# A change to a kernel

A Trainium2 kernel in Tile. Each change is traced through the code before it is run; then its result is given, and at the end why.

## The inputs

From the reference program:

~~~python
D_MODEL = 1024
BATCH = 1
SEQ = 512
DEPTH = 1
DEC_BATCH = 8
DEC_SEQ = 4
PAST_LEN = 2048
PAGE_SIZE = 128
MIX_W = D_MODEL
ATT_W = MIX_W // 2
HG_W = MIX_W - ATT_W
ATT_DH = 64
ATT_H = ATT_W // ATT_DH
DIL_PATTERNS = ((128, 1), (512, 4), (2048, 16))
MAX_WINDOW = 2048
Q_BLOCK = 128
HG_DK = 128
HG_H = HG_W // HG_DK
HG_DV = HG_W // HG_H
HG_CHUNK = 64
N_MEM = 256
X_H = 4
X_DH = 128
X_W = X_H * X_DH
D_FF = 2816
CONV_W = 3
EPS = 1e-6
IN_COLS = 3 * ATT_W + 4 * HG_W
IN_SPLITS = (ATT_W, 2 * ATT_W, 3 * ATT_W, 3 * ATT_W + HG_W, 3 * ATT_W + 2 * HG_W, 3 * ATT_W + 3 * HG_W)
kernel_name = 'hymba_hgrn2_dilated_decoder_step'
_drawn_inputs = setup_inputs
def setup_inputs(seed: int = 0) -> dict:
    key = jax.random.key(seed)
    ks = iter(jax.random.split(key, 40))
    nrm = lambda shape, scale=1.0: jax.random.normal(next(ks), shape, jnp.float32) * scale
    gain = lambda shape: 1.0 + 0.02 * jax.random.normal(next(ks), shape, jnp.float32)
    win_buf = min(MAX_WINDOW, PAST_LEN)
    return {
        'x_prompt': nrm((BATCH, SEQ, D_MODEL)),
        'x_sample': nrm((DEC_BATCH, DEC_SEQ, D_MODEL)),
        'cache_win_k': nrm((DEPTH, DEC_BATCH, win_buf, ATT_H, ATT_DH)),
        'cache_win_v': nrm((DEPTH, DEC_BATCH, win_buf, ATT_H, ATT_DH)),
        'state_hgrn': nrm((DEPTH, DEC_BATCH, HG_H, HG_DK, HG_DV), 0.1),
        'state_ffn_conv': nrm((DEPTH, DEC_BATCH, CONV_W - 1, D_FF)),
        'cache_mem_k': nrm((DEPTH, DEC_BATCH, N_MEM, X_H, X_DH)),
        'cache_mem_v': nrm((DEPTH, DEC_BATCH, N_MEM, X_H, X_DH)),
        'mem_prompt': nrm((BATCH, N_MEM, D_MODEL)),
        'hg_lb_logits': nrm((DEPTH + 1, HG_W)),
        'norm_mix': gain((DEPTH, D_MODEL)),
        'w_in': nrm((DEPTH, D_MODEL, IN_COLS), D_MODEL ** -0.5),
        'att_out_norm': gain((DEPTH, ATT_W)),
        'hg_out_norm': gain((DEPTH, HG_W)),
        'w_out': nrm((DEPTH, MIX_W, D_MODEL), MIX_W ** -0.5),
        'norm_cross': gain((DEPTH, D_MODEL)),
        'norm_mem': gain((DEPTH, D_MODEL)),
        'w_cq': nrm((DEPTH, D_MODEL, X_W), D_MODEL ** -0.5),
        'w_ck': nrm((DEPTH, D_MODEL, X_W), D_MODEL ** -0.5),
        'w_cv': nrm((DEPTH, D_MODEL, X_W), D_MODEL ** -0.5),
        'w_co': nrm((DEPTH, X_W, D_MODEL), X_W ** -0.5),
        'norm_ffn': gain((DEPTH, D_MODEL)),
        'w_gate': nrm((DEPTH, D_MODEL, D_FF), D_MODEL ** -0.5),
        'w_up': nrm((DEPTH, D_MODEL, D_FF), D_MODEL ** -0.5),
        'conv_w': nrm((DEPTH, CONV_W, D_FF), CONV_W ** -0.5),
        'conv_b': nrm((DEPTH, D_FF), 0.01),
        'w_down': nrm((DEPTH, D_FF, D_MODEL), D_FF ** -0.5),
        'norm_final': gain((D_MODEL,)),
    }
def setup_inputs(seed=0):
    import zlib
    import numpy as np
    out = dict(_drawn_inputs(seed))
    spreads = {}
    factors = {'att_out_norm': 4.812,
     'hg_out_norm': 8.0,
     'norm_cross': 8.0,
     'norm_mem': 2.866,
     'norm_ffn': 7.433,
     'conv_b': 34.638,
     'norm_final': 30.057}
    for name, (base, spread) in spreads.items():
        noise = np.random.default_rng([zlib.crc32(name.encode()), seed]).standard_normal(out[name].shape)
        drawn = base * np.exp(spread * noise) if base else spread * noise
        out[name] = __import__('jax').numpy.asarray(drawn.astype(out[name].dtype))
    for name, factor in factors.items():
        out[name] = (out[name] * factor).astype(out[name].dtype)
    return out
~~~

## The kernel

This version passes the check below. Parts that the changes do not touch are left out, as marked.

~~~python
import math
from contextlib import ExitStack, contextmanager
import numpy as np
import concourse.bass as bass
import concourse.tile as tile
from concourse import mybir
from concourse._compat import with_exitstack
F32 = mybir.dt.float32
F32R = mybir.dt.float32r
AF = mybir.ActivationFunctionType
ALU = mybir.AluOpType
AX = mybir.AxisListType
D = 1024
SEQ = 512
NB = 8
TS = 4
NS = NB * TS
N = SEQ + NS
# ... lines 19 to 40 left out
HT = N // 2
# ... lines 42 to 46 left out
ROWS = [16 * i + j for i in range(96) for j in range(TS)] + list(range(1536, 2048))
# ... lines 48 to 60 left out
WO_EARLY = 7
NCK = NR // 128
VEC_COLS = {}
CST_COLS = {}
def _span(table, name, n):
    at = sum(b - a for a, b in table.values())
    table[name] = (at, at + n)
for _n, _c in (("norm_mix", KT), ("norm_cross", KT), ("norm_mem", KT), ("norm_ffn", KT), ("norm_final", KT),
               ("att_out_norm", 4), ("hg_out_norm", 4), ("lb0", 4), ("lb1", 4), ("conv_w0", FT), ("conv_w1", FT),
               ("conv_w2", FT), ("conv_b", FT)):
    _span(VEC_COLS, _n, _c)
for _n, _c in (("ident", 128), ("ones", 128), ("blk64", 128), ("dbias", NR + 2 * NS),
               ("mask_a", 96), ("mask_b", 96), ("mask_s", 96), ("batch", 4), ("h8", 8), ("h4", 4), ("sel8", 16),
               ("sel4", 16), ("sel32", 32), ("own", 2)):
    _span(CST_COLS, _n, _c)
NHELD = max(b for _, b in CST_COLS.values())
_span(CST_COLS, "abias", NH * 512)
NVEC = max(b for _, b in VEC_COLS.values())
NCST = max(b for _, b in CST_COLS.values())
def _counts(d):
    d = np.asarray(d)
    return (((d >= 0) & (d <= 128)).astype(np.int64) + ((d >= 0) & (d <= 512) & (d % 4 == 0))
            + ((d >= 0) & (d <= 2048) & (d % 16 == 0)))
def _log_counts(d):
    c = _counts(d)
    return np.where(c > 0, np.log(np.maximum(c, 1)), NEG)
def _constants():
    c = np.zeros((128, NCST), np.float32)
    def put(name, a):
        lo, hi = CST_COLS[name]
        c[:a.shape[0], lo:hi] = a.reshape(a.shape[0], hi - lo)
    p = np.arange(128)
    put("ident", np.eye(128))
    put("ones", np.ones((128, 128)))
    put("blk64", (p[:, None] // 64 == p[None, :] // 64).astype(np.float32))
    dist = 384 + p[:, None] - np.arange(512)[None, :]
    slopes = 2.0 ** -(np.arange(NH) + 1.0)
    put("abias", np.stack([-m * dist + _log_counts(dist) for m in slopes], 1))
    h = (p % 32) // TS
    t = p % TS
    rows = np.array(ROWS)
    d = PAST + t[:, None] - rows[None, :]
    old = np.where(_counts(d) > 0, -slopes[h][:, None] * d + _log_counts(d), NEG)
    parts = [old]
    for g in range(2):
        b = g * 4 + p // 32
        col = np.arange(NS)
        dn = t[:, None] - (col % TS)[None, :]
        ok = (b[:, None] == (col // TS)[None, :]) & (_counts(dn) > 0)
        parts.append(np.where(ok, -slopes[h][:, None] * dn + _log_counts(dn), NEG))
    put("dbias", np.concatenate(parts, 1))
    s, u = p % 32, np.arange(32)
    def level(w):
        if w == 0:
            return s[:, None] == u[None, :]
        return ((s[:, None] // (2 * w) == u[None, :] // (2 * w)) & ((s[:, None] // w) % 2 == 0)
                & ((u[None, :] // w) % 2 == 1))
    put("mask_a", np.stack([level(w) for w in (4, 8, 16)], 1).astype(np.float32))
    put("mask_b", np.stack([level(w) for w in (0, 1, 2)], 1).astype(np.float32))
    put("mask_s", np.stack([level(w) for w in (0, 1, 2)], 1).astype(np.float32))
    put("batch", ((p[:64, None] % 32 // TS) == 4 * (p[:64, None] // 32) + np.arange(4)[None, :]).astype(np.float32))
    put("h8", (h[:, None] == np.arange(8)[None, :]).astype(np.float32))
    put("h4", (h[:, None] == np.arange(4)[None, :]).astype(np.float32))
    bt = (p // 32) * TS + t
    put("sel8", (bt[:, None] == np.arange(16)[None, :]).astype(np.float32))
    put("sel32", (p[:, None] % 32 == np.arange(32)[None, :]).astype(np.float32))
    put("own", ((p[:, None] % 32) // TS == 4 * np.arange(2)[None, :] + p[:, None] // 32).astype(np.float32))
    put("sel4", ((bt[:, None] == np.arange(16)[None, :]) & (h[:, None] < 4)).astype(np.float32))
    return c
class Sides:
    def __init__(self):
        self.live = []
    def add(self, gen):
        self.live.append(gen)
        return gen
    def pump(self):
        for g in list(self.live):
            if next(g, self) is self:
# ... lines 139 to 142 left out
class Job:
    def __init__(self, fn, deps, main, lead):
        self.fn, self.main, self.lead, self.told = fn, main, lead, False
        self.deps = [d for d in deps if d is not None]
# ... lines 147 to 193 left out
        self.engine, self.number, self.main = engine, number, main
        self.calls, self.length, self.lag, self.bytes, self.port, self.codes = [], 0.0, 0.2, 0, False, 0
        self.work, self.mode, self.left_in = 0.0, None, None
        self.deps, self.users, self.tiles = set(), [], set()
        self.gate, self.lead, self.after = None, None, set()
# ... lines 199 to 206 left out
class Tape:
# ... lines 208 to 219 left out
        for name, engine in (("tensor", "PE"), ("scalar", "ACT"), ("vector", "DVE"), ("gpsimd", "POOL"), ("sync", "SP")):
            setattr(self, name, _Engine(self, engine, getattr(nc, name)))
    def tile(self, pool, shape, dt, **kw):
        t = pool.tile(shape, dt, **kw)
        name = t.tensor.name if hasattr(t, "tensor") else t[:, 0:1].tensor.name
        self.widths[name] = int(np.prod(shape[1:]))
# ... lines 226 to 240 left out
    def put(self, engine, call, outs, ins, length, lag=None, size=0, port=False, codes=0, work=0.0, mode=None):
        main = self.in_main and engine == "PE"
        cur = self.cur
        if not (cur is not None and cur.engine == engine and cur.main == main and (engine == "PE" or self.joined)):
# ... lines 245 to 248 left out
            if self.gate_at is not None:
# ... lines 250 to 264 left out
        if mode is not None:
            cur.length += self.SWITCH * (cur.mode is not None and cur.left_in != mode)
            cur.mode, cur.left_in = cur.mode or mode, mode
        cur.port |= port
        if lag is not None:
            cur.lag = lag
        for ap, write in [(a, False) for a in ins] + [(a, True) for a in outs]:
            at = self.area(ap)
            if at is None:
# ... lines 274 to 282 left out
            for other in found:
                step, w, q0, q1, have = other
                if step is not cur and (write or w) and q0 < p1 and p0 < q1 and have & bits:
# ... lines 286 to 290 left out
            if write and engine == "PE":
                if name in self.writer and self.writer[name] is not cur:
# ... lines 293 to 304 left out
    def mark(self, attr):
# ... lines 306 to 315 left out
    def main(self):
        return self.mark("in_main")
    def together(self):
        return self.mark("joined")
    def as_written(self):
        return self.mark("kept")
    def due(self):
        for s in self.steps:
            s.users = []
            ready = max([d.soon + d.takes() for d in s.deps] + [0.0])
            if s.gate is not None:
# ... lines 327 to 330 left out
            else:
                s.begin = s.soon + (self.SLACK if s.lead is None else 100.0)
# ... lines 333 to 343 left out
    def run(self):
# ... lines 345 to 350 left out
        for _ in range(self.ROUNDS):
            done = self.order()
            end = max(s.end for s in done if s.engine == "PE") + self.cold if done else None
            if done and (best is None or end < best[0]):
# ... lines 355 to 362 left out
    def order(self):
# ... lines 364 to 384 left out
        now, clock, bus, todo, done, burst, first = 0.0, [0.0, 0.0], 0.0, len(self.steps), [], False, None
# ... lines 386 to 393 left out
        def held_back(s, after=0):
# ... lines 395 to 414 left out
        ran, cold, mode = [], [0.0, -10.0], (128, 128)
# ... lines 416 to 498 left out
        while todo:
# ... lines 500 to 511 left out
            if free["PE"] <= now + 1e-9:
# ... lines 513 to 518 left out
                if side and first is None:
                    first = now
                even = [s for s in side if s.mode == s.left_in == mode == (128, 128)]
                if side and (burst or even or not main or sum(s.length for s in side) >= self.BURST
                             or now - first > self.PATIENCE
# ... lines 524 to 527 left out
                    else:
                        burst, first = True, None
# ... lines 530 to 547 left out
class _Engine:
    def __init__(self, tape, name, real):
        self.tape, self.name, self.real = tape, name, real
    def __getattr__(self, method):
        call = getattr(self.real, method)
        tape, engine = self.tape, self.name
        def take(*args, **kw):
# ... lines 555 to 557 left out
            outs = [a for a in [kw.get("out", args[0] if args else None), kw.get("accum_out")] if hasattr(a, "ap")]
# ... lines 559 to 561 left out
            if method == "dma_start":
                size = 4 * int(np.prod(outs[0].shape))
                return tape.put(engine, lambda: call(*args, **kw), outs, ins, 0.1, 0.3, size)
            if engine == "PE":
                n, m, k = int(np.prod(args[2].shape[1:])), outs[0].shape[0], args[1].shape[0]
# ... lines 567 to 591 left out
            return tape.put(engine, lambda: call(*args, **kw), outs, ins, length, lag, size, port, codes, work, mode)
        return take
@with_exitstack
def tile_decoder_step(ctx: ExitStack, tc: tile.TileContext, xT, memT, kwT, vw, s0, conv_in, mkT, mv, vecs, cst,
# ... lines 596 to 598 left out
    one = ctx.enter_context(tc.tile_pool(name="one", bufs=1))
# ... lines 600 to 605 left out
    def A(name, shape=None, dt=F32):
        return tape.tile(act, shape or [128, FW], dt, tag="a", name=name, bufs=NA)
# ... lines 608 to 610 left out
        return tape.tile(one, [128, n], F32, tag=f"small{n}", name=name, bufs=16)
# ... lines 612 to 628 left out
    sums = tape.tile(one, [128, mid - 128], F32R, name="sums")
# ... lines 630 to 634 left out
    def C(name):
        lo, hi = CST_COLS[name]
        if hi <= 128:
            return cs[:, lo:hi]
        return sums[:, lo - 128:hi - 128].bitcast(F32) if hi <= mid else cs2[:, lo - mid:hi - mid]
# ... lines 640 to 654 left out
    class Weights:
# ... lines 656 to 691 left out
        def take_pair(self, name):
# ... lines 693 to 701 left out
            found = {"A11": top[0:4], "A12": top[4:8]}
# ... lines 703 to 761 left out
    def passes(ps, w, xs, n0, n, order, first=True, last=True):
        for at, i in enumerate(order):
            (hi, lo), (xh, xl) = w[i], xs[i]
            for j, (a, b) in enumerate(((hi, xh), (hi, xl), (lo, xh))):
                nc.tensor.matmul(ps[:, :n], a, b[:, n0:n0 + n], start=(first and at == 0 and j == 0),
# ... lines 767 to 769 left out
        ps = PD(f"ps_{name}_{n0}")
# ... lines 771 to 778 left out
    def dense_by_half(xs, count, name, evac, after=None):
        held = []
        for c, cut in enumerate(CUTS):
# ... lines 782 to 785 left out
            for m in range(count if after is not None else 0):
# ... lines 787 to 796 left out
    def exact(src, name, c0, c1, of=None):
        hi, lo = (A(f"{p}_{name}_{c0}", [128, FW], F32R) for p in ("rh", "rl"))
        nc.scalar.activation(hi[:, c0:c1], src[:, c0:c1] if of is None else of, AF.Copy if of is None else AF.Square)
        nc.vector.tensor_tensor(lo[:, c0:c1], src[:, c0:c1], hi[:, c0:c1].bitcast(F32), op=ALU.subtract)
        return hi, lo
    def rsqrt_rows(acc, c0, c1, mat, width, r, name, rest=None):
        for n0, m in ((c0, c1 - c0),) if c1 - c0 <= 512 else CUTS:
            ps = (PX if rest is None else PDEC)(f"psr_{name}_{n0}")
            parts = acc if isinstance(acc, tuple) else (acc,)
            for i, part in enumerate(parts):
                nc.tensor.matmul(ps[:, :m], mat if len(parts) == 1 else mat_r(mat), part[:, n0:n0 + m], start=i == 0,
                                 stop=rest is None and i == len(parts) - 1)
            if rest is not None:
# ... lines 810 to 817 left out
        def add(self, src, n0=0, adder=None, apart=False):
# ... lines 819 to 833 left out
    r_mix, mix_acc = A("r_mix"), A("acc_mix")
    def x_load(i, c0, c1):
        nc.sync.dma_start(xin[i][:, c0:c1], xT[128 * i:128 * i + 128, c0:c1])
    first = [A(f"h{n}0") for n in "fqg"]
# ... lines 838 to 863 left out
    with tape.as_written():
# ... lines 865 to 912 left out
        for n0, n in CUTS:
            ps = PD(f"psr_mix_{n0}")
            with tape.main():
                nc.tensor.matmul(ps[:, :n], C("ones"), mix_acc[:, n0:n0 + n], start=True, stop=True)
            nc.scalar.activation(r_mix[:, n0:n0 + n], ps[:, :n], AF.Ln, bias=eps, scale=1.0 / D)
            nc.scalar.activation(r_mix[:, n0:n0 + n], r_mix[:, n0:n0 + n], AF.Exp, scale=-0.5)
# ... lines 919 to 932 left out
    def proj_evac(out, scale, ps, n0, n):
        if scale is None:
            nc.vector.tensor_tensor(out[:, n0:n0 + n], ps[:, :n], r_mix[:, n0:n0 + n], op=ALU.mult)
        else:
            nc.vector.scalar_tensor_tensor(out[:, n0:n0 + n], ps[:, :n], scale, r_mix[:, n0:n0 + n],
                                           op0=ALU.mult, op1=ALU.mult)
    for t in range(3):
        for c, (n0, n) in enumerate(CUTS):
            proj_evac(first[t], None, banks[t][c], n0, n)
    mix_blocks = {}
    def make_blocks():
        for j, name in enumerate(("B11", "B21", "B12", "B22")):
            c0 = HT * (j // 2)
            mix_blocks[name] = [tuple(t[:, c0:c0 + HT] for t in xs[4 * (j % 2) + k]) for k in range(4)]
        for k in range(KT):
            nc.scalar.activation(xin[k][:, :N], xin[k][:, :N], AF.Copy, scale=V("norm_mix", k))
        for kp in range(2):
# ... lines 950 to 955 left out
                                      (u_, x_, b11, ALU.subtract), (v_, b21, u_, ALU.add)):
                    nc.vector.tensor_tensor(out, a, b, op=op)
            for n in "XUTV":
                hi, lo = (A(f"x{n}{p}{kp}", [128, 2, HT], F32R) for p in "hl")
                nc.scalar.copy(hi, made[n])
                nc.vector.tensor_tensor(lo, made[n], hi.bitcast(F32), op=ALU.subtract)
                mix_blocks.setdefault(n, []).extend((hi[:, i, :], lo[:, i, :]) for i in range(2))
    def proj_pair(names):
        name, outs = names[0], [A(n) for n in names]
        w = ws.take_pair(name)
        a, c, d, kept = PD(f"ps_a{name}"), PD(f"ps_c{name}"), PX(f"ps_d{name}"), A(f"kept{name}")
        z, r = kept[:, :HT], kept[:, HT:N]
        def product(ps, wn, xn, first, mark=None):
            with tape.main():
                if mark is not None:
                    nc.tensor.matmul(mark[:, :HT], w[wn][0][0], mix_blocks[xn][0][0], start=True, stop=True)
                for k in range(4):
                    (hi, lo), (xh, xl) = w[wn][k], mix_blocks[xn][k]
                    for i, (l, x_) in enumerate(((hi, xh), (hi, xl), (lo, xh))):
                        nc.tensor.matmul(ps[:, :HT], l, x_, start=first and k == 0 and i == 0, stop=k == 3 and i == 2,
                                         skip_group_check=True)
            if wn not in ("S1", "S4", "A12"):
                sides.pump()
        def difference(c0, sub):
            out = outs[1][:, c0:c0 + HT]
            nc.vector.tensor_tensor(out, c[:, :HT], sub, op=ALU.subtract)
            ROWS_ON(nc).tensor_tensor(out, out, r_mix[:, c0:c0 + HT], op=ALU.mult)
        product(a, "A11", "B11", True, d)
        nc.scalar.copy(d[:, :HT], a[:, :HT])
        product(c, "S3", "X", True)
        product(a, "S2", "U", False)
        nc.scalar.copy(z, a[:, :HT])
        product(d, "A12", "B21", False)
        proj_evac(outs[0], None, d, 0, HT)
        product(a, "S1", "T", False)
        nc.scalar.copy(r, a[:, :HT])
        difference(HT, r)
        product(a, "S4", "B22", False)
        proj_evac(outs[0], None, a, HT, HT)
        product(c, "A22", "V", False)
        difference(0, z)
        return outs
    def proj_in(name, scale=None):
        out = A(name)
        dense(xs, name, lambda ps, n0, n: proj_evac(out, scale, ps, n0, n))
        return out
    def by_token(src, name):
        ps = PX(f"pst_{name}")
        for c in range(4):
            nc.tensor.transpose(ps[:, 128 * c:128 * c + 128], src[:, 128 * c:128 * c + 128], C("ident"))
        return ps
    def by_token_s(src, out):
        nc.tensor.matmul(out, src[:, SEQ:N], C("ident"), start=True, stop=True)
    qbd = tape.tile(strm, [128, NB, 4, 32], F32, tag="qbd", name="qbd_win", bufs=1)
    nc.gpsimd.memset(qbd, 0.0)
    knew, knew_in = tape.tile(strm, [128, 4, NS], F32, name="knew"), []
    vnew, vnew_in = tape.tile(strm, [NS, 512], F32, name="vnew"), []
    dbias = C("dbias")
    def fill_qbd(p, q):
        for hh in range(2):
            rows = slice(64 * hh, 64 * hh + 64)
            at = 8 * p + 4 * hh
            nc.gpsimd.tensor_copy(qbd[rows, :, p, at:at + 4], q[rows, SEQ:N].rearrange("p (b t) -> p b t", t=TS))
    tiles = [0, 0]
# ... lines 1020 to 1025 left out
    def decode_attention():
        dec_p = []
        for g in range(2):
            s = tape.tile(strm, [128, NR + NS], F32, tag="ds", name=f"ds{g}", bufs=2)
            mx = small(f"dmx{g}", 2)
            for hf in range(2):
                ps = PDEC(f"psd{g}{hf}")
                n = HALF + (NS if hf else 0)
# ... lines 1034 to 1051 left out
                if hf:
                    m2 = small(f"dm2{g}")
                    nc.vector.tensor_tensor_reduce(s[:, NR:], ps[:, HALF:n], dbias[:, NR + NS * g:NR + NS * g + NS],
# ... lines 1055 to 1062 left out
        for g in range(2):
            s = dec_p[g]
            pts = []
            for half in range(2):
                pt = A(f"dpt{g}{half}")
                ps = PX(f"psdt{g}{half}")
                for c in range(4):
                    ck = 4 * half + c
                    if ck < NCK:
                        nc.tensor.transpose(ps[:, 128 * c:128 * c + 128], s[:, 128 * ck:128 * ck + 128], C("ident"))
                    else:
                        nc.tensor.transpose(ps[:NS, 128 * c:128 * c + 128], s[:, NR:NR + NS], C("ident"))
                if half == 0:
                    nc.scalar.copy(pt[:, :512], ps)
                else:
                    nc.scalar.copy(pt[:, :384], ps[:, :384])
                    nc.scalar.copy(pt[:NS, 384:512], ps[:NS, 384:512])
                pts.append(pt)
            po = PDEC(f"psdo{g}")
            for ck in range(NCK):
                for fh in range(2):
                    yield from beat()
                    vs = stream.take()
                    for b in range(4):
                        at = 128 * (ck % 4) + 32 * b
                        nc.tensor.matmul(po[32 * b:32 * b + 32, 256 * fh:256 * fh + 256],
                                         pts[ck // 4][:, at:at + 32], vs[b], start=ck == 0 and fh == 0,
                                         stop=ck == NCK - 1, skip_group_check=True)
            own_blocks(om_old[g], po, g)
            nc.vector.tensor_copy(pnew[g], pts[1][:NS, 384:512])
# ... lines 1093 to 1096 left out
    pnew = [tape.tile(strm, [NS, 128], F32, name=f"pnew{g}") for g in range(2)]
    dden = [tape.tile(strm, [128, 1], F32, name=f"drec{g}") for g in range(2)]
    attS = tape.tile(strm, [128, 4, NS], F32, name="attS")
    def own_blocks(out, ps, g):
        nc.vector.scalar_tensor_tensor(out[:, :512].rearrange("p (h d) -> p h d", h=8),
                                       ps.rearrange("p (h d) -> p h d", h=8), dden[g],
                                       C("h8")[:, :, None].to_broadcast([128, 8, 64]), op0=ALU.mult, op1=ALU.mult)
    def decode_finish(out):
# ... lines 1105 to 1114 left out
        for g in range(2):
            for p in range(4):
                at = slice(32 * p + 16 * g, 32 * p + 16 * g + 16)
                nc.tensor.matmul(px[:, at], oms[g][:, 128 * p:128 * p + 128], C("sel8"), start=True, stop=True)
# ... lines 1119 to 1122 left out
        rsqrt_rows(sq, 0, 128, C("blk64"), 64, r, "attS")
# ... lines 1124 to 1127 left out
    def att_parts(p):
        if mixed[p] is None:
            mixed[p] = (R(f"am{p}h"), R(f"am{p}l"))
    def prompt_attention(p, q, k, v):
# ... lines 1132 to 1138 left out
        S, P, T, PT, dens = {}, {}, {}, {}, {}
# ... lines 1140 to 1144 left out
        def scores(group):
            for hh in range(2):
                S[group, hh] = PX(f"psS{p}{group[0]}{hh}")
            for qb in group:
                nk = 128 * qb + 128
                for hh in range(2):
                    rows = slice(64 * hh, 64 * hh + 64)
                    nc.tensor.matmul(S[group, hh][:, at(qb):at(qb) + nk], q[rows, 128 * qb:128 * qb + 128],
                                     k[rows, :nk], start=True, stop=True)
        def softmax(group):
            for hh in range(2):
# ... lines 1156 to 1158 left out
                for i, qb in enumerate(group):
                    cols = slice(at(qb), at(qb) + 128 * qb + 128)
                    nc.vector.tensor_tensor_reduce(pt[:, cols], S[group, hh][:, cols],
# ... lines 1162 to 1165 left out
                for i, qb in enumerate(group):
                    cols = slice(at(qb), at(qb) + 128 * qb + 128)
                    nc.scalar.activation(pt[:, cols], pt[:, cols], AF.Exp, bias=mx[:, i:i + 1],
                                         accum_out=den[:, i:i + 1])
        def normalise(group):
            for hh in range(2):
                den = dens[group, hh]
                nc.vector.reciprocal(den[:, :len(group)], den[:, :len(group)])
                for i, qb in enumerate(group):
                    cols = slice(at(qb), at(qb) + 128 * qb + 128)
                    if hh:
                        nc.scalar.activation(P[group, hh][:, cols], P[group, hh][:, cols], AF.Copy,
                                             scale=den[:, i:i + 1])
                    else:
                        nc.vector.tensor_scalar(P[group, hh][:, cols], P[group, hh][:, cols], den[:, i:i + 1], None,
                                                op0=ALU.mult)
        def turn(group):
            for hh in range(2):
                T[group, hh] = PX(f"psT{p}{group[0]}{hh}")
                for kt in range(width(group) // 128):
                    sl = slice(128 * kt, 128 * kt + 128)
                    nc.tensor.transpose(T[group, hh][:, sl], P[group, hh][:, sl], C("ident"))
# ... lines 1188 to 1195 left out
        def values(group):
            for qb in group:
                for kt in range(qb + 1):
                    sl = slice(at(qb) + 128 * kt, at(qb) + 128 * kt + 128)
# ... lines 1200 to 1205 left out
        for group in groups:
# ... lines 1207 to 1209 left out
            if spare is None:
                spare = S[group, 1][:NS, 384:512]
# ... lines 1212 to 1226 left out
    def hgrn(h, f, q, gt, v):
# ... lines 1228 to 1239 left out
        bank = {}
# ... lines 1241 to 1246 left out
        def diag_sample(lhs, rhs, slot):
            nc.tensor.matmul(bank["b"][:NS, 384 + 32 * slot:416 + 32 * slot], lhs[:, SEQ:N], rhs[:, SEQ:N],
                             start=True, stop=True)
        def level_ops(w):
# ... lines 1251 to 1260 left out
            last = half(f, 1)[:, :, w - 1:w].to_broadcast([128, nb, w])
            nc.gpsimd.tensor_tensor(half(G, 0), half(G, 0), last, op=ALU.mult)
            last = half(f, 0)[:, :, w - 1:w].to_broadcast([128, nb, w])
            nc.vector.tensor_tensor(half(f, 1), half(f, 1), last, op=ALU.mult)
            return kq
        def level_products(w, kq):
            tape.cut()
            if w <= 2:
                diag_blocks(kq, kq, bank["b"], w)
                diag_sample(kq, kq, w)
            elif w <= 16:
                if "a" not in bank:
                    bank["a"] = PX(f"psA{h}")
                diag_blocks(kq, kq, bank["a"], {4: 0, 8: 1, 16: 2}[w])
            elif w == 32:
                bank["l"] = PX(f"psL{h}")
                for c in range(4):
                    for j in (0, 64):
                        t0 = 128 * c + j
                        nc.tensor.matmul(bank["l"][j:j + 32, 128 * c + j + 32:128 * c + j + 64], kq[:, t0:t0 + 32],
                                         kq[:, t0 + 32:t0 + 64], start=True, stop=True)
            else:
                for c in range(4):
                    t0 = 128 * c
                    nc.tensor.matmul(bank["l"][0:64, t0 + 64:t0 + 128], kq[:, t0:t0 + 64], kq[:, t0 + 64:t0 + 128],
                                     start=True, stop=True)
        v4 = lambda t: t[:, :384].rearrange("p (l c t) -> p l c t", l=3, c=4)
        m4 = lambda m: m.rearrange("p (l t) -> p l t", l=3)[:, :, None, :].to_broadcast([128, 3, 4, 32])
        kq = {1: level_ops(1)}
        kq[2] = level_ops(2)
        nc.vector.scalar_tensor_tensor(gt[:, :N], gt[:, :N], V("hg_out_norm", h), sg_[:, :N], op0=ALU.mult,
                                       op1=ALU.mult)
        bank["b"] = PX(f"psB{h}")
        diag_blocks(k, q, bank["b"], 0)
        diag_sample(k, q, 0)
        for w in (1, 2):
            level_products(w, kq.pop(w))
        kq[4] = level_ops(4)
        kq[8] = level_ops(8)
        for w in (4, 8):
            level_products(w, kq.pop(w))
        tmp, tmp2, sml = A(f"htm{h}"), A(f"htn{h}"), A(f"hsm{h}")
        vs, ks, ats = sml[:2 * NS, 0:128], sml[:2 * NS, 128:256], sml[:NS, 256:352]
        nc.vector.tensor_tensor(v4(tmp), v4(bank["b"]), m4(C("mask_b")), op=ALU.mult)
        nc.vector.tensor_tensor(ats, bank["b"][:NS, 384:480], C("mask_s")[:NS, :], op=ALU.mult)
        kq[16] = level_ops(16)
        kq[32] = level_ops(32)
        AT = A(f"hAT{h}", [128, 4, 128])
        nc.gpsimd.memset(AT, 0.0)
        level_products(16, kq.pop(16))
        for i in range(2):
            by_token_s(v, bank["a"][NS * i:NS * i + NS, 384:512])
        level_products(32, kq.pop(32))
        kq[64] = level_ops(64)
        st = [A(f"hst{h}{i}", [128, 4, 128]) for i in range(2)]
        for i in range(2):
            nc.sync.dma_start(st[i], s0[4 * i:4 * i + 4, h].rearrange("b k v -> k b v"))
        ftot, ftots = small(f"ftot{h}", 4), small(f"ftots{h}", 8)
        nc.vector.tensor_tensor(k[:, :N], k[:, :N], G[:, :N], op=ALU.mult)
        nc.vector.tensor_copy(ftot, f[:, 127:SEQ:128])
        nc.vector.tensor_copy(ftots, f[:, SEQ + 3:N:4])
        nc.vector.tensor_tensor(q[:, :N], q[:, :N], f[:, :N], op=ALU.mult)
        nc.scalar.copy(vs, bank["a"][:2 * NS, 384:512])
        nc.vector.tensor_tensor(v4(tmp2), v4(bank["a"]), m4(C("mask_a")), op=ALU.mult)
        level_products(64, kq.pop(64))
        tape.cut()
        pst = by_token(v, f"hv{h}")
        tape.cut()
        psk = by_token(k, f"hk{h}")
        tape.cut()
        pin = PX(f"psin{h}")
        for i in range(2):
            by_token_s(k, pin[NS * i:NS * i + NS, 256:384])
        b4 = bank["l"].rearrange("p (c t) -> p c t", c=4)
        vtok, kt = A(f"hvt{h}"), A(f"hkt{h}")
        nc.scalar.copy(AT[0:64, :, 64:128], b4[0:64, :, 64:128])
        nc.scalar.copy(AT[0:32, :, 32:64], b4[0:32, :, 32:64])
        nc.scalar.copy(AT[64:96, :, 96:128], b4[64:96, :, 96:128])
        nc.scalar.copy(vtok[:, :512], pst)
        nc.scalar.copy(kt[:, :512], psk)
        nc.scalar.copy(ks, pin[:2 * NS, 256:384])
        nc.vector.tensor_tensor(tmp[:, :384], tmp[:, :384], tmp2[:, :384], op=ALU.add)
        vm = A(f"hvm{h}", [128, 4, 128])
        nc.gpsimd.tensor_tensor(vm[:2 * NS], vs[:, None, :].to_broadcast([2 * NS, 4, 128]),
                                C("batch")[:2 * NS, :, None].to_broadcast([2 * NS, 4, 128]), op=ALU.mult)
        nc.vector.tensor_tensor(ats[:, :32], ats[:, :32], ats[:, 32:64], op=ALU.add)
        nc.vector.tensor_tensor(ats[:, :32], ats[:, :32], ats[:, 64:96], op=ALU.add)
        nc.vector.tensor_tensor(tmp[:, :128], tmp[:, :128], tmp[:, 128:256], op=ALU.add)
        for j in range(4):
            rows = slice(32 * j, 32 * j + 32)
            nc.vector.tensor_tensor(AT[rows, :, 32 * j:32 * j + 32],
                                    tmp[rows, :128].rearrange("p (c t) -> p c t", c=4),
                                    tmp[rows, 256:384].rearrange("p (c t) -> p c t", c=4), op=ALU.add)
        U, pus = PX(f"psU{h}"), [PX(f"psu{h}{i}") for i in range(2)]
        for c in range(4):
            sl = slice(128 * c, 128 * c + 128)
            nc.tensor.matmul(U[:, sl], kt[:, sl], vtok[:, sl], start=True, stop=True)
        tape.cut()
        for i in range(2):
            for j in range(4):
                nc.tensor.matmul(pin[32 * j:32 * j + 32, 128 * i:128 * i + 128], q[:, SEQ:N], st[i][:, j, :],
                                 start=True, stop=True)
        tape.cut()
        for i in range(2):
            rows = slice(NS * i, NS * i + NS)
            nc.tensor.matmul(pus[i], ks[rows], vm[rows].rearrange("p b v -> p (b v)"), start=True, stop=True)
        S = A(f"hS{h}")
        nc.vector.tensor_copy(S[:, :128], U[:, :128])
        for c in range(1, 4):
            sl = slice(128 * c, 128 * c + 128)
            nc.vector.scalar_tensor_tensor(S[:, sl], S[:, 128 * c - 128:128 * c], ftot[:, c:c + 1], U[:, sl],
                                           op0=ALU.mult, op1=ALU.add)
        inter = A(f"hin{h}", [128, 2, 128])
        nc.vector.tensor_tensor(inter, pin[:, :256].rearrange("p (g v) -> p g v", g=2),
                                C("own")[:, :, None].to_broadcast([128, 2, 128]), op=ALU.mult)
        leave(st_out[h], S[:, 384:512])
        for i in range(2):
            for j in range(4):
                b = 4 * i + j
                nc.vector.scalar_tensor_tensor(st[i][:, j, :], st[i][:, j, :], ftots[:, b:b + 1],
                                               pus[i][:, 128 * j:128 * j + 128], op0=ALU.mult, op1=ALU.add)
            leave(ss_out[4 * i:4 * i + 4, h].rearrange("b k v -> k b v"), st[i])
        po = PX(f"pso{h}")
        for c in range(4):
            sl = slice(128 * c, 128 * c + 128)
# ... lines 1386 to 1389 left out
        pos = pin[:, 384:512]
        nc.tensor.matmul(pos[:, :NS], vs[:NS], ats[:, :32], start=True, stop=False)
        for i in range(2):
            nc.tensor.matmul(pos[:, :NS], inter[:, i, :], C("sel32"), start=False, stop=i == 1)
        o = A(f"ho{h}")
        nc.scalar.copy(o[:, :SEQ], po)
        nc.scalar.copy(o[:, SEQ:N], pos[:, :NS])
# ... lines 1397 to 1408 left out
    def each(kind, at, scale=None):
# ... lines 1410 to 1416 left out
    def memory_in():
# ... lines 1418 to 1426 left out
        for i in range(4):
            m, hi_lo = mraw[i], (R(f"mmh{i}"), R(f"mml{i}"))
            for a in range(2):
                cut = slice(256 * a, 256 * a + 256)
# ... lines 1431 to 1441 left out
    def project_v(*at):
        vs = each("v", at)
        for p, v in zip(at, vs):
            leave(vT_out[128 * p:128 * p + 128, :], v[:, :N])
        for p, v in zip(at, vs):
            prompt_attention(p, qT[p], kT[p], v)
    def project_hgrn(what, h):
        names = [f"h{n}{h}" for n in "fqg"] + [f"hv{h}"]
        if h == 0:
            f, q, gt, v = first + [proj_in(names[3])]
# ... lines 1452 to 1475 left out
    ps = PX("psr_mem")
    nc.tensor.matmul(ps[:, :NMEM], C("ones"), mem_acc[0][:, :NMEM], start=True, stop=True)
    for t in range(2):
        nc.tensor.matmul(ps[:, NMEM + 2 * t:NMEM + 2 * t + 2], mem_acc[0][:, 128 * t:128 * t + 128],
                         C("ones")[:, :2], start=True, stop=True)
# ... lines 1481 to 1486 left out
        def evac(ps, n0, n, h=h):
# ... lines 1488 to 1493 left out
    for c in range(4):
        ws.take()
        for i in range(2):
            hi, lo = (t.rearrange("p k c -> p (k c)") for t in ws.whole[ws.i - 1][i][:2])
            xh, xl = mems[2 * c + i]
            with tape.main():
                for t in range(2):
                    tok = slice(128 * t, 128 * t + 128)
# ... lines 1502 to 1513 left out
    class NextNorm:
# ... lines 1515 to 1517 left out
        def take(self, m, c, apart=False):
            n0, n = CUTS[c]
            if self.hl[m] is None:
# ... lines 1521 to 1523 left out
        def rows(self, c):
            n0, n = CUTS[c]
            if c or self.name != "cx":
                rsqrt_rows(self.ssq.acc, n0, n0 + n, C("ones"), D, self.r, self.name, self.ssq.rest if c else None)
# ... lines 1528 to 1543 left out
    for m, (w, ps) in enumerate(held):
# ... lines 1545 to 1547 left out
    for m, (w, ps) in enumerate(held):
# ... lines 1549 to 1552 left out
    cross_in.rows(0)
    cross_in.rows(1)
# ... lines 1555 to 1566 left out
        nc.vector.tensor_tensor(lo, ps, hi.bitcast(F32), op=ALU.subtract)
    def softmax_exp(ps, pt, name):
        mx, den = small(f"cmx{name}", 2), small(f"cden{name}", 2)
        nc.vector.tensor_reduce(mx, ps.rearrange("p (a n) -> p a n", a=2), axis=AX.X, op=ALU.max, negate=True)
        for a in range(2):
            sl = slice(256 * a, 256 * a + 256)
            nc.scalar.activation(pt[:, sl], ps[:, sl], AF.Exp, bias=mx[:, a:a + 1], accum_out=den[:, a:a + 1])
        return den
    def softmax_scale(pt, den):
        nc.vector.reciprocal(den, den)
        for a, eng in ((0, nc.vector), (1, nc.gpsimd)):
            sl = slice(256 * a, 256 * a + 256)
# ... lines 1579 to 1586 left out
    def cross_sample():
# ... lines 1588 to 1593 left out
        for g in range(2):
            pst = PX(f"ps_cst{g}")
            for c in range(2):
                nc.tensor.transpose(pst[:, 128 * c:128 * c + 128], spt[:, 256 * g + 128 * c:256 * g + 128 * c + 128],
                                    C("ident"))
# ... lines 1599 to 1602 left out
        for g in range(2):
            po = PX(f"ps_cso{g}")
            for c in range(2):
                for fh in range(2):
                    vs = stream.take()
                    for b in range(4):
                        nc.tensor.matmul(po[32 * b:32 * b + 32, 256 * fh:256 * fh + 256],
                                         pts[g][:, 128 * c + 32 * b:128 * c + 32 * b + 32], vs[b],
                                         start=c == 0 and fh == 0, stop=c == 1, skip_group_check=True)
            om = A(f"com{g}")
            nc.vector.tensor_tensor(om[:, :512].rearrange("p (h d) -> p h d", h=4),
                                    po.rearrange("p (h d) -> p h d", h=4),
                                    C("h4")[:, :, None].to_broadcast([128, 4, 128]), op=ALU.mult)
            oms.append(om)
        pcs = PX("ps_cos")
        for g in range(2):
            for h in range(XH):
                at = 32 * h + 16 * g
                nc.tensor.matmul(pcs[:, at:at + 16], oms[g][:, 128 * h:128 * h + 128], C("sel4"), start=True,
# ... lines 1622 to 1624 left out
    def cross_prompt(h, part):
        ps = PX(f"ps_cp{h}{part}")
# ... lines 1627 to 1637 left out
        for c in range(2):
            for a in range(2):
                nc.tensor.transpose(pst[:, 256 * c + 128 * a:256 * c + 128 * a + 128],
                                    pt[:, 256 * a + 128 * c:256 * a + 128 * c + 128], C("ident"))
# ... lines 1642 to 1661 left out
    def cq_after(h, c):
# ... lines 1663 to 1665 left out
        if c:
            nc.gpsimd.tensor_copy(cqbd[:, :, h, 4 * h:4 * h + 4],
                                  cqT[h][:, SEQ:N].rearrange("p (b t) -> p b t", t=TS))
# ... lines 1669 to 1672 left out
    def co_evac(m, ps, n0, n):
        add_to(m)(ps, n0, n)
        ffn_in.take(m, int(n0 > 0), m == KT - 1 and n0 > 0)
        if m == 1 and n0:
            with tape.main():
                ffn_in.rows(0)
# ... lines 1679 to 1700 left out
    def by_batch(t):
        return t.rearrange("p (b t) -> p b t", t=TS)
# ... lines 1703 to 1719 left out
    def conv(j, deps, _=True):
        def first():
# ... lines 1722 to 1734 left out
        return job(gate, job(taps, job(first, *deps)))
    def gated(j, deps, times=True):
        def product():
            up, c = ups[j], hid[j]
            nc.vector.tensor_tensor(up[:, :SEQ], up[:, :SEQ], c[:, :SEQ], op=ALU.mult)
# ... lines 1740 to 1754 left out
        whole[j] = [job(product, *deps), job(product_s, *deps)] if times else deps
# ... lines 1756 to 1764 left out
    def load_sum(name, a, b, more=0.0):
# ... lines 1766 to 1769 left out
    def load_split(name, src, k, lead):
        box = {}
        def parts(src):
            return src if isinstance(src, list) else [(slice(0, k), src)]
# ... lines 1774 to 1818 left out
                    nc.vector.tensor_tensor(out, of(box["ps"]), of(r_ffn[:, n0:n0 + n]), op=ALU.mult)
# ... lines 1820 to 1858 left out
    class DownPair:
        def __init__(self, k0, m, tokens, a22):
# ... lines 1861 to 1865 left out
            first, top = load_a(f"A1{name}", by_k(w_down[m][:, whole_k]), 4, 12.0 - 2.0)
# ... lines 1867 to 1902 left out
        def product(self, bank, a, b, first, *deps):
            box, c, low = self.w[a]
            side, lows = self.tokens
            def fn():
                if first:
                    self.s[bank] = (PDEC if bank == "c" else PD)(f"ps_{bank}w{self.m}")
                ps, w, xs = self.s[bank], pairs_of(box)[c], side(b)
                for k in range(2):
                    (hi, lo), (xh, xl) = w[k], xs[k]
                    for i, (l, r) in enumerate(((hi, xh), (hi, xl), (lo, xh))):
                        nc.tensor.matmul(ps[:, :HT], l, r, start=first and k == 0 and i == 0, stop=k == 1 and i == 2,
                                         skip_group_check=True)
            return later.pe(fn, low, *lows[b], *deps)
        def copy(self):
            self.s["d"] = PD(f"ps_dw{self.m}")
            nc.scalar.copy(self.s["d"][:, :HT], self.s["a"][:, :HT])
        def add(self, i, c, bank, op=ALU.add):
# ... lines 1920 to 1967 left out
    class Pair:
        def __init__(self, kind, j, gates):
# ... lines 1970 to 1977 left out
            first = job(load, lead=13.0 + more)
# ... lines 1979 to 2012 left out
        def product(self, bank, a, b, first, *deps):
            def fn():
                if first:
                    self.s[bank] = PX(f"ps_{bank}{self.name}")
                ps, w, xs = self.s[bank], pairs_of(self.w[a]), b_side(b)
                for k in range(4):
                    (hi, lo), (xh, xl) = w[k], xs[k]
                    for i, (l, r) in enumerate(((hi, xh), (hi, xl), (lo, xh))):
                        nc.tensor.matmul(ps[:, :HT], l, r, start=first and k == 0 and i == 0, stop=k == 3 and i == 2,
                                         skip_group_check=True)
            return later.pe(fn, self.low[a], tok_low[b, 0], tok_low[b, 1], *deps)
# ... lines 2024 to 2075 left out
    before = None
    def mark_down():
        for ps in (PD("ps_mark_a"), PD("ps_mark_d"), PDEC("ps_mark_c")):
            nc.tensor.matmul(ps[:, :HT], b_side("B11")[0][0][:, :128], b_side("B11")[0][0], start=True, stop=True)
# ... lines 2080 to 2093 left out
        before = unit
# ... lines 2095 to 2114 left out
        ps = PF(f"ps_dz{m}_{c}")
# ... lines 2116 to 2127 left out
        ps = PX(f"psr_final{c}")
# ... lines 2129 to 2169 left out
    class LastPair:
# ... lines 2171 to 2216 left out
        def product(self, bank, a, b, first):
            if first:
                self.s[bank] = PX(f"ps_{bank}z{self.m}")
            ps = self.s[bank]
            with tape.main():
                for i in range(4):
                    (hi, lo), (xh, xl) = self.w[a][i], last_blocks[b][i]
                    for j, (l, r) in enumerate(((hi, xh), (hi, xl), (lo, xh))):
                        nc.tensor.matmul(ps[:, :HT], l, r, start=first and i == 0 and j == 0, stop=i == 3 and j == 2,
                                         skip_group_check=True)
        def add(self, m, c, src, op=ALU.add, eng=None):
# ... lines 2228 to 2300 left out
    before = None
# ... lines 2302 to 2308 left out
        before = p
    for m, ps in early_banks.items():
# ... lines 2311 to 2325 left out
def _layout(i):
    c = np.ascontiguousarray
    def cols(v):
# ... lines 2329 to 2357 left out
def kernel(**inputs):
# ... lines 2359 to 2363 left out
    args = [nc.dram_tensor(f"in_{n}", a.shape, F32, kind="ExternalInput").ap() for n, a in arrays.items()]
    args += [nc.dram_tensor(f"out_{n}", s, F32, kind="ExternalOutput").ap() for n, s in _OUTS]
# ... lines 2366 to 2386 left out
~~~

## The check

Each version is built for the chip and then run in the instruction-level simulator with its race detector on. The run must end, and the outputs must be finite and agree with the reference within bounds. A version can fail by a data race, a semaphore race, a deadlock, NaN or inf, wrong values, a read of memory that it has not written, or a refusal by the build. The simulator fills memory that was never written with NaN and refuses most reads of bytes that still belong to an earlier tile. Tile gives a tile its slot at its first write; tiles of one tag take their slots in the order in which the code first writes them, while other ready work may be reordered; a deadlock over slots is found when the kernel is built.

## Change 1, to the kernel above

~~~diff
--- before.py
+++ after.py
@@ -70,7 +70,7 @@
                ("conv_w2", FT), ("conv_b", FT)):
     _span(VEC_COLS, _n, _c)
 for _n, _c in (("ident", 128), ("ones", 128), ("blk64", 128), ("dbias", NR + 2 * NS),
-               ("mask_a", 96), ("mask_b", 96), ("mask_s", 96), ("batch", 4), ("h8", 8), ("h4", 4), ("sel8", 16),
+               ("mask_a", 96), ("mask_b", 96), ("mask_s", 96), ("batch", 2), ("h8", 8), ("h4", 4), ("sel8", 16),
                ("sel4", 16), ("sel32", 32), ("own", 2)):
     _span(CST_COLS, _n, _c)
 NHELD = max(b for _, b in CST_COLS.values())
@@ -118,7 +118,7 @@
     put("mask_a", np.stack([level(w) for w in (4, 8, 16)], 1).astype(np.float32))
     put("mask_b", np.stack([level(w) for w in (0, 1, 2)], 1).astype(np.float32))
     put("mask_s", np.stack([level(w) for w in (0, 1, 2)], 1).astype(np.float32))
-    put("batch", ((p[:64, None] % 32 // TS) == 4 * (p[:64, None] // 32) + np.arange(4)[None, :]).astype(np.float32))
+    put("batch", ((p[:, None] % 32 // TS) == 2 * (p[:, None] // 32) + np.arange(2)[None, :]).astype(np.float32))
     put("h8", (h[:, None] == np.arange(8)[None, :]).astype(np.float32))
     put("h4", (h[:, None] == np.arange(4)[None, :]).astype(np.float32))
     bt = (p // 32) * TS + t
@@ -1300,7 +1300,7 @@
         for w in (4, 8):
             level_products(w, kq.pop(w))
         tmp, tmp2, sml = A(f"htm{h}"), A(f"htn{h}"), A(f"hsm{h}")
-        vs, ks, ats = sml[:2 * NS, 0:128], sml[:2 * NS, 128:256], sml[:NS, 256:352]
+        vs, ks, ats = sml[:, 0:128], sml[:, 128:256], sml[:NS, 256:352]
         nc.vector.tensor_tensor(v4(tmp), v4(bank["b"]), m4(C("mask_b")), op=ALU.mult)
         nc.vector.tensor_tensor(ats, bank["b"][:NS, 384:480], C("mask_s")[:NS, :], op=ALU.mult)
         kq[16] = level_ops(16)
@@ -1308,7 +1308,7 @@
         AT = A(f"hAT{h}", [128, 4, 128])
         nc.gpsimd.memset(AT, 0.0)
         level_products(16, kq.pop(16))
-        for i in range(2):
+        for i in range(4):
             by_token_s(v, bank["a"][NS * i:NS * i + NS, 384:512])
         level_products(32, kq.pop(32))
         kq[64] = level_ops(64)
@@ -1320,7 +1320,7 @@
         nc.vector.tensor_copy(ftot, f[:, 127:SEQ:128])
         nc.vector.tensor_copy(ftots, f[:, SEQ + 3:N:4])
         nc.vector.tensor_tensor(q[:, :N], q[:, :N], f[:, :N], op=ALU.mult)
-        nc.scalar.copy(vs, bank["a"][:2 * NS, 384:512])
+        nc.scalar.copy(vs, bank["a"][:, 384:512])
         nc.vector.tensor_tensor(v4(tmp2), v4(bank["a"]), m4(C("mask_a")), op=ALU.mult)
         level_products(64, kq.pop(64))
         tape.cut()
@@ -1329,7 +1329,7 @@
         psk = by_token(k, f"hk{h}")
         tape.cut()
         pin = PX(f"psin{h}")
-        for i in range(2):
+        for i in range(4):
             by_token_s(k, pin[NS * i:NS * i + NS, 256:384])
         b4 = bank["l"].rearrange("p (c t) -> p c t", c=4)
         vtok, kt = A(f"hvt{h}"), A(f"hkt{h}")
@@ -1338,11 +1338,11 @@
         nc.scalar.copy(AT[64:96, :, 96:128], b4[64:96, :, 96:128])
         nc.scalar.copy(vtok[:, :512], pst)
         nc.scalar.copy(kt[:, :512], psk)
-        nc.scalar.copy(ks, pin[:2 * NS, 256:384])
+        nc.scalar.copy(ks, pin[:, 256:384])
         nc.vector.tensor_tensor(tmp[:, :384], tmp[:, :384], tmp2[:, :384], op=ALU.add)
-        vm = A(f"hvm{h}", [128, 4, 128])
-        nc.gpsimd.tensor_tensor(vm[:2 * NS], vs[:, None, :].to_broadcast([2 * NS, 4, 128]),
-                                C("batch")[:2 * NS, :, None].to_broadcast([2 * NS, 4, 128]), op=ALU.mult)
+        vm = A(f"hvm{h}", [128, 2, 128])
+        nc.gpsimd.tensor_tensor(vm, vs[:, None, :].to_broadcast([128, 2, 128]),
+                                C("batch")[:, :, None].to_broadcast([128, 2, 128]), op=ALU.mult)
         nc.vector.tensor_tensor(ats[:, :32], ats[:, :32], ats[:, 32:64], op=ALU.add)
         nc.vector.tensor_tensor(ats[:, :32], ats[:, :32], ats[:, 64:96], op=ALU.add)
         nc.vector.tensor_tensor(tmp[:, :128], tmp[:, :128], tmp[:, 128:256], op=ALU.add)
@@ -1361,9 +1361,10 @@
                 nc.tensor.matmul(pin[32 * j:32 * j + 32, 128 * i:128 * i + 128], q[:, SEQ:N], st[i][:, j, :],
                                  start=True, stop=True)
         tape.cut()
-        for i in range(2):
-            rows = slice(NS * i, NS * i + NS)
-            nc.tensor.matmul(pus[i], ks[rows], vm[rows].rearrange("p b v -> p (b v)"), start=True, stop=True)
+        for g in range(4):
+            rows, cols = slice(NS * g, NS * g + NS), slice(256 * (g % 2), 256 * (g % 2) + 256)
+            nc.tensor.matmul(pus[g // 2][:, cols], ks[rows], vm[rows].rearrange("p b v -> p (b v)"), start=True,
+                             stop=True)
         S = A(f"hS{h}")
         nc.vector.tensor_copy(S[:, :128], U[:, :128])
         for c in range(1, 4):
~~~

### Trace

1. The hunks, in order.
 a. `CST_COLS`: `batch` shrinks from 4 to 2 columns, so later constants move down by 2.
 b. `put("batch", ...)`: a 64-row by 4 mask becomes a 128-row by 2 mask.
 c. `vs` and `ks` become all 128 partitions of `sml` (tag "a"). `ats` is unchanged.
 d. `by_token_s(v, bank["a"][...])` runs 4 times, on partitions 0..127, columns 384:512.
 e. The ScalarE copy of `vs` reads all 128 partitions of that bank region.
 f. `by_token_s(k, pin[...])` runs 4 times, on columns 256:384.
 g. The copy of `ks` is widened. `vm` becomes [128, 2, 128], and its GpSimd product covers 128 partitions.
 h. The `pus` products go from 2 matmuls with 512 columns each to 4 with 256 columns each, at rows 0, 32, 64 and 96, two per bank.

2. Constants. Both the offsets and the fill come from `CST_COLS`, through `_span`, `put` and `C`. The new array has shape 128 x 2 = hi - lo, so the reshape holds. `h8`, `h4`, `sel8`, `own` and the rest follow by name. The lines that set `mid` are left out. `C` splits by `hi <= mid`, and no printed line fixes a number there. The held constants shrink by 8 bytes per partition, so space is no issue.

3. Do the mask and the output columns name the same batch? Partition p = 32g + s belongs to token s, of batch s // 4. The mask keeps it in slot a when s // 4 == 2g + a.
 - g = 0: batches 0 and 1 go to `pus[0]` columns 0:256.
 - g = 1: batches 2 and 3 go to `pus[0]` columns 256:512.
 - g = 3: batches 6 and 7 go to `pus[1]` columns 256:512.
 The reader uses b = 4i + j at `pus[i][:, 128*j:...]`. For b = 7, i = 1 and j = 3, so the columns are 384:512, which is g = 3, a = 1. The arithmetic agrees.

4. Are the new rows of `vs` and `ks` written before they are read? `by_token_s` multiplies `src[:, SEQ:N]` (K = 128, M = 32) by `ident`, and writes 32 partitions starting at 0, 32, 64 and 96. All 128 rows of columns 384:512 in `bank["a"]` are filled, then copied. `diag_blocks` for levels 4, 8 and 16 uses slots 0 to 2; `v4` reads columns 0:384, so nothing lands on 384:512. In `pin`, columns 256:384 are filled on every partition. The inter products use columns 0:256, and `pos` uses 384:512. Each fill matmul is complete by itself, so another matmul's bit clear costs no partial sum. Every byte read has a writer.

5. Can those four column-tile writes collide? Each one contracts all 128 rows and differs only in its output quadrant. The Trainium skill's PSUM page says that different column tiles may access one bank in disjoint partitions at the same time. No conflict arises in d or f.

6. Engine legality. `vm` is an SBUF product on GpSimd: both inputs and the output are in SBUF, with shape [128, 2, 128] throughout. 256 elements per partition fit the slot, because the tag already holds [128, 4, 128] tiles. GpSimd touches no PSUM. The copies of `vs` and `ks` are ScalarE reads of PSUM into SBUF. `vs[:NS]`, used later for `pos`, still means rows 0..31. The number and order of tag "a" allocation calls are unchanged, so an added slot cycle is unlikely. Operands starting at partition 96 fall on one of the allowed row-tile positions 0/32/64/96.

7. Now hunk h:
 `nc.tensor.matmul(pus[g // 2][:, cols], ks[rows], vm[rows].rearrange(...), start=True, stop=True)`.
 - g = 0: K = 32, partitions 0..31, row tile 0. Output is all 128 partitions of `pus[0]`, columns 0:256 (bytes 0..1023 of the bank).
 - g = 1: K = 32, partitions 32..63, row tile 32. Output is all 128 partitions of `pus[0]`, columns 256:512 (bytes 1024..2047 of the same 2 KiB bank).
 - g = 2: row tile 64, `pus[1]`, columns 0:256.
 - g = 3: row tile 96, `pus[1]`, columns 256:512.
 The bytes are disjoint, but each pair shares one bank in all four quadrants.

8. Does anything keep g = 0 and g = 1 apart in time? Their row groups are disjoint, so both can run in the array together. The Trainium skill's TensorE page describes such row-tiled matmuls as concurrent, starting about 4 ns apart, while 256 columns take over 100 ns to stream. Its PSUM page says that different row tiles must not access one bank at the same time, that software has to synchronise them, and that disjoint columns do not help. In-order start and end on the TensorE queue does not remove the overlap. The four calls follow one `tape.cut()` with no other instruction between them. Both are TensorE instructions, and Tile gives two of those in one bank queue order only, which does not suffice across row tiles. No semaphore wait lies between them. The suspicion stands.

9. Did the earlier form have the same overlap? Row tile 0 wrote `pus[0]` and row tile 32 wrote `pus[1]`: two row tiles, two banks. `scores` likewise puts its halves 0..63 and 64..127 in separate tiles `S[group, 0]` and `S[group, 1]`. The `pos` group mixes K = 32 on rows 0..31 with K = 128, but those row groups overlap, so they are not two disjoint row tiles. The conflict is new in this change.

10. Could the scheduler in `Tape` separate the pairs? Its joining and ordering lines are partly left out. The printed part keeps successive calls on the same PE with the same `main` setting in one step, and the cut is before the loop, not inside it. Even another matmul placed between them would not be a wait on completion.

11. Accumulation bits: g = 1 with `start=True` clears the bits of `pus[0]`, while g = 0's result is already complete data. Bits are cleared and data is not, so the values alone would survive. The reader, VectorE's state update, waits on both writes through the tile.

12. Weighing. The mask, shapes, written bytes and slots all close. What remains is the pair g = 0, 1 in `pus[0]`, repeated as g = 2, 3 in `pus[1]`: simultaneous writes from different row tiles into the same bank and quadrants, with no wait between them. It occurs for every head, from the first `hgrn` call. The forecast is a PSUM bank conflict reported as a data race; some doubt remains over whether the detector flags disjoint columns.

Verdict before the run: it fails with a data race (chance of passing: 14 in 100).

### Result

The version failed with a data race.

~~~text
PsumBankConflict: PSUM bank conflict (core 0): PE WRITE(psu00_201) and the earlier PE WRITE(psu00_201) both use PSUM bank 0, partitions 0-31, and nothing orders them: the earlier instruction is PE instruction #555 and engine PE is only synchronized with PE instructions through #546. PSUM collision: two Tensor Engine matmuls from different row tiles (stationary operands at SBUF partitions 0 and 32, tiling mode 32x128) write the same PSUM bank quadrant (partitions 0-127 and 0-127) without ordering. The PE array runs different row tiles of one tiling mode concurrently; on trn2 this is NRT error 1004 (PSUM_COLLISION) at 4 or more fp32 columns per matmul and silently wrong sums at 1-2 columns.
Prior Instruction I-3107 :  PE Matmult wait:S[Activation_49]>=68 out=[dt.float32@psu00_201_set:[[512, 128], [1, 256]]] in=[dt.float32@hvm0_199_set:[[256, 32], [1, 256]], dt.float32@hsm0_184_set+128:[[544, 32], [1, 128]]] start_tensor_calc=True stop_tensor_calc=True tile_size=(32, 128) tile_position=(0, 0) 
Current Instruction I-3108 :  PE Matmult out=[dt.float32@psu00_201_set+256:[[512, 128], [1, 256]]] in=[dt.float32@hvm0_199_set+8192:[[256, 32], [1, 256]], dt.float32@hsm0_184_set+17536:[[544, 32], [1, 128]]] start_tensor_calc=True stop_tensor_calc=True tile_size=(32, 128) tile_position=(32, 0)  update:S[PE_49]+=2
~~~

## Trying a fix

Steps 7 and 8 already found it. The message's `psu00_201` is `pus[0]` of head 0; its row tiles 0 and 32 are g = 0 and g = 1, at columns 0 and 256. PE is synchronized through #546 only, short of #555.

~~~diff
--- before.py
+++ after.py
@@ -1362,8 +1362,11 @@
                                  start=True, stop=True)
         tape.cut()
-        for g in range(4):
-            rows, cols = slice(NS * g, NS * g + NS), slice(256 * (g % 2), 256 * (g % 2) + 256)
-            nc.tensor.matmul(pus[g // 2][:, cols], ks[rows], vm[rows].rearrange("p b v -> p (b v)"), start=True,
-                             stop=True)
+        def state_products(i):
+            for r in range(2):
+                g = 2 * i + r
+                rows = slice(NS * g, NS * g + NS)
+                nc.tensor.matmul(pus[r][:, :256], ks[rows], vm[rows].rearrange("p b v -> p (b v)"), start=True,
+                                 stop=True)
+        state_products(0)
         S = A(f"hS{h}")
         nc.vector.tensor_copy(S[:, :128], U[:, :128])
@@ -1377,8 +1380,11 @@
         leave(st_out[h], S[:, 384:512])
         for i in range(2):
+            if i:
+                state_products(i)
             for j in range(4):
                 b = 4 * i + j
+                at = 128 * (j % 2)
                 nc.vector.scalar_tensor_tensor(st[i][:, j, :], st[i][:, j, :], ftots[:, b:b + 1],
-                                               pus[i][:, 128 * j:128 * j + 128], op0=ALU.mult, op1=ALU.add)
+                                               pus[j // 2][:, at:at + 128], op0=ALU.mult, op1=ALU.add)
             leave(ss_out[4 * i:4 * i + 4, h].rearrange("b k v -> k b v"), st[i])
         po = PX(f"pso{h}")
~~~

Row tiles 0 and 32 now write different banks. Row tiles 64 and 96 overwrite the same 256 columns only after VectorE has read them, and those reads wait for the first pair. Batch 4i + j is read from `pus[j // 2]` at column 128 * (j % 2), which matches the mask. No tile is added, and every use of `pus` still precedes `po`. The left-out ordering lines of `Tape`, which must carry the overwrite's dependency, are the main risk, and a small one. Chance of passing: 87 in 100.

The patched version passed the check.

The run confirms that the patched version passes; it was not run on a chip. The patch cures the fault: the second pair's overwrite waits for VectorE's reads, which wait for the first pair. It keeps four row groups and the two-column mask, but gives up overlap between the two pairs and the full-bank `pus` layout. That `Tape` carries this dependency rested on left-out lines, as the forecast said. No other printed place needs mending.

## Why change 1 failed

The Trainium skill's PSUM page gives the rule: different row tiles of one tiling mode can run at the same time and may not write one bank quadrant unordered. Neither queue order nor disjoint columns satisfy it. Before the change, each of the two row tiles had its own PSUM tile, and two live tiles never share a bank.

A chip would be harmed too (not run): these matmuls have 256 fp32 columns, and the skill page measured error 1004 at 4 or more.

The trace in hindsight. The forecast of the failure was right. Steps 7 and 8 decided it, and both hold. Recounts agree: 256 fp32 columns are 1024 bytes, two such halves fill 2048, and 256 / 2.4 GHz is about 107 ns. Step 4 rested partly on the unprinted body of `diag_blocks`, and step 10 on partly unprinted scheduling lines. The doubt in step 12, whether disjoint columns would be flagged, is settled: the checker reports them. Step 11 goes too far in calling g = 0's result "already complete data": by step 8 nothing had waited for g = 0, so it could still be writing when g = 1 started. The patched version keeps the widened mask, `vs`, `ks` and `vm`, and its pass showed no second fault behind the first.

To carry over. When a change spreads products with K below 128 over more row groups, list for each matmul the start partition of its stationary operand and its output bank. Two different row tiles of one tiling mode writing one bank quadrant need a completion wait, an explicit drain or separate PSUM tiles, even at disjoint columns.
